# A change to a kernel

A Trainium2 kernel in Tile. Each change is traced through the code before it is run; then its result is given, and at the end why.

## The inputs

From the reference program:

~~~python
D_MODEL = 2048
BATCH = 1
SEQ = 512
DEPTH = 1
MIX_WIDTH = D_MODEL
HG_DK = 128
HG_DV = 128
HG_HEADS = (MIX_WIDTH // 2) // HG_DV
HG_K = HG_HEADS * HG_DK
HG_V = HG_HEADS * HG_DV
GDN_DK = 128
GDN_DV = 128
GDN_HEADS = (MIX_WIDTH - HG_V) // GDN_DV
GDN_K = GDN_HEADS * GDN_DK
GDN_V = GDN_HEADS * GDN_DV
CONV_W = 4
CHUNK = 64
D_FF = 4 * D_MODEL
N_DIR = 2
EPS = 1e-6
IN_SPLITS = (HG_K, HG_K, HG_K, HG_V, HG_V,
             GDN_K, GDN_K, GDN_V, GDN_V,
             N_DIR * GDN_HEADS, N_DIR * GDN_HEADS)
IN_COLS = sum(IN_SPLITS)
kernel_name = "hymba_style_hgrn2_gated_deltanet_encoder_layer"
_first_inputs = setup_inputs
_narrow_inputs = setup_inputs
~~~

The reference program's inputs, by name, type and shape:

~~~text
x: float32 [1, 512, 2048]
norm1_w: float32 [1, 2048]
w_in: float32 [1, 2048, 9248]
hg_lb_logits_fwd: float32 [2, 1024]
hg_lb_logits_bwd: float32 [2, 1024]
hg_norm_w: float32 [1, 128]
gdn_conv_w: float32 [1, 4, 3072]
gdn_a_log: float32 [1, 2, 8]
gdn_dt_bias: float32 [1, 2, 8]
gdn_norm_w: float32 [1, 128]
w_out: float32 [1, 2048, 2048]
norm2_w: float32 [1, 2048]
w_mlp_in: float32 [1, 2048, 8192]
w_mlp_out: float32 [1, 8192, 2048]
final_norm_w: float32 [2048]
~~~

## The kernel

This version passes the check below. Parts that the changes do not touch are left out, as marked.

~~~python
from contextlib import ExitStack
import concourse.bass as bass
from concourse import mybir
from concourse._compat import with_exitstack
from concourse.masks import make_identity
F32 = mybir.dt.float32
F32R = mybir.dt.float32r
I32 = mybir.dt.int32
AF = mybir.ActivationFunctionType
ALU = mybir.AluOpType
AX = mybir.AxisListType
PSUM = bass.MemoryType.PSUM
DRAM = bass.MemoryType.DRAM
P = 128
T = 512
NT = T // P
D = 2048
KT = D // P
FF = 4 * D
HD = 128
NH = 8
EPS = 1e-6
BIG = 1e30
DK_SCALE = HD ** -0.5
HQ, HFF, HFB, HI, HG, GQ, GK, GV, GZ, GB = (i * 1024 for i in range(10))
@with_exitstack
def encoder_layer_kernel(ctx, tc, x, norm1_w, w_in, lb_fwd, lb_bwd, hg_norm_w, conv_w,
# ... lines 28 to 30 left out
    act, dve, pool, pe, sp = nc.scalar, nc.vector, nc.gpsimd, nc.tensor, nc.sync
    x = x[0]
    w_in, w_out, w_mlp_in, w_mlp_out = w_in[0], w_out[0], w_mlp_in[0], w_mlp_out[0]
    out = out[0]
    def show(name, ap):
        if dbg and name in dbg:
            sp.dma_start(dbg[name], ap)
    const = ctx.enter_context(tc.tile_pool(name="const", bufs=1))
    big = ctx.enter_context(tc.tile_pool(name="big", bufs=1))
    wp = ctx.enter_context(tc.tile_pool(name="wp", bufs=1))
    small = ctx.enter_context(tc.tile_pool(name="small", bufs=2))
    psp = ctx.enter_context(tc.tile_pool(name="psp", bufs=2, space=PSUM))
    psm = ctx.enter_context(tc.tile_pool(name="psm", bufs=6, space=PSUM))
    dram = ctx.enter_context(tc.tile_pool(name="dram", bufs=1, space=DRAM))
    RAW_BUFS, HL_BUFS = 3, 3
    SUB_RATE = 1000.0
    def bank(name):
        return psm.tile([P, 512], F32, tag="mx", name=name)
    def pbank(name):
        return psp.tile([P, 512], F32, tag="pj", name=name)
    def split(raw, name):
        wh = wp.tile([P, 1024], F32R, tag="wh", name="wh_" + name, bufs=HL_BUFS)
        wl = wp.tile([P, 1024], F32R, tag="wl", name="wl_" + name, bufs=HL_BUFS)
        act.activation(wh, raw, AF.Copy)
        dve.tensor_tensor(wl, raw, wh.bitcast(F32), ALU.subtract)
        return wh, wl
    def load_cols(w, k0, c0, name):
        with tc.high_priority():
            raw = wp.tile([P, 1024], F32, tag="raw", name="raw_" + name, bufs=RAW_BUFS)
            sp.dma_start(raw.rearrange("p (k c) -> p k c", c=P),
                         w[k0 * P:(k0 + 8) * P, c0:c0 + P].rearrange("(k p) c -> p k c", p=P))
            wh, wl = split(raw, name)
        return wh.rearrange("p (k c) -> p k c", c=P), wl.rearrange("p (k c) -> p k c", c=P)
    def load_rows(w, k0, c0, name):
        with tc.high_priority():
            raw = wp.tile([P, 1024], F32, tag="raw", name="raw_" + name, bufs=RAW_BUFS)
            sp.dma_start(raw.rearrange("p (k c) -> p k c", c=512),
                         w[k0 * P:(k0 + 2) * P, c0:c0 + 512].rearrange("(k p) c -> p k c", p=P))
            wh, wl = split(raw, name)
        return wh.rearrange("p (k c) -> p k c", c=512), wl.rearrange("p (k c) -> p k c", c=512)
    def mm3(ps, ah, al, bh, bl, start, stop):
        pe.matmul(ps, ah, bh, start=start, stop=False)
        pe.matmul(ps, ah, bl, start=False, stop=False)
        return pe.matmul(ps, al, bh, start=False, stop=stop)
    def project(w, c0, rh, rl, name, width=P):
        ps = pbank("pj_" + name)
        for half in range(2):
            if width == P:
                wh, wl = load_cols(w, half * 8, c0, f"{name}_{half}")
            else:
                with tc.high_priority():
                    raw = wp.tile([P, 1024], F32, tag="raw", name=f"raw_{name}_{half}", bufs=RAW_BUFS)
                    rv = raw.rearrange("p (k c) -> p k c", c=P)
                    pool.memset(rv, 0.0)
                    sp.dma_start(rv[:, :, 0:width],
                                 w[half * 1024:(half + 1) * 1024, c0:c0 + width].rearrange("(k p) c -> p k c", p=P))
                    wh, wl = split(raw, f"{name}_{half}")
                wh = wh.rearrange("p (k c) -> p k c", c=P)
                wl = wl.rearrange("p (k c) -> p k c", c=P)
            for quarter in range(2):
                for j in range(quarter * 4, quarter * 4 + 4):
                    k = half * 8 + j
                    mm3(ps, wh[:, j], wl[:, j], rh[:, k], rl[:, k], k == 0, k == KT - 1)
                yield ps
    ident = const.tile([P, P], F32, name="ident")
    make_identity(nc, ident)
    eps_c = const.tile([P, 1], F32, name="eps_c")
    dve.memset(eps_c, EPS)
    mhalf = const.tile([P, 1], F32, name="mhalf")
    dve.memset(mhalf, -0.5)
    phalf = const.tile([P, 1], F32, name="phalf")
    dve.memset(phalf, 0.5)
    vec = const.tile([P, 66], F32, name="vec")
    N1, N2, LBF, LBB, HGN, GDN = 0, 16, 32, 48, 64, 65
    ph1 = ExitStack()
    c1 = ph1.enter_context(tc.tile_pool(name="c1", bufs=1))
    wk = ph1.enter_context(tc.tile_pool(name="wk", bufs=1))
    WK_BUFS = 20
    def work(name):
        return wk.tile([P, 512], F32, tag="w", name=name, bufs=WK_BUFS)
    def v4(ap):
        return ap.rearrange("p (n t) -> p n t", t=P)
    convc = c1.tile([P, 96], F32, name="convc")
    lbc = c1.tile([P, 4, 8], F32, name="lbc")
    def small_vectors():
        rows = work("vrows")
        sp.dma_start(rows[0:16, 0:P], norm1_w[0].rearrange("(k p) -> k p", p=P))
        sp.dma_start(rows[16:32, 0:P], norm2_w[0].rearrange("(k p) -> k p", p=P))
        sp.dma_start(rows[32:48, 0:P], lb_fwd.rearrange("r (k p) -> (r k) p", p=P))
        sp.dma_start(rows[48:64, 0:P], lb_bwd.rearrange("r (k p) -> (r k) p", p=P))
        sp.dma_start(rows[64:65, 0:P], hg_norm_w)
        sp.dma_start(rows[65:66, 0:P], gdn_norm_w)
        sp.dma_start(rows[0:96, P:2 * P], conv_w[0].rearrange("w (k p) -> (w k) p", p=P))
        pv = bank("pvec")
        pe.transpose(out=pv[:, 0:66], in_=rows[0:66, 0:P], identity=ident[0:66, 0:66])
        pe.transpose(out=pv[:, 128:224], in_=rows[0:96, P:2 * P], identity=ident[0:96, 0:96])
        dve.tensor_copy(vec, pv[:, 0:66])
        dve.tensor_copy(convc, pv[:, 128:224])
    def lower_bounds():
        mx = small.tile([P, 8], F32, name="lbmx")
        e0 = small.tile([P, 8], F32, name="lbe0")
        e1 = small.tile([P, 8], F32, name="lbe1")
        for d, base in ((0, LBF), (1, LBB)):
            l0, l1 = vec[:, base:base + 8], vec[:, base + 8:base + 16]
            dve.tensor_tensor(mx, l0, l1, ALU.max)
            dve.tensor_tensor(e0, l0, mx, ALU.subtract)
            dve.tensor_tensor(e1, l1, mx, ALU.subtract)
            act.activation(e0, e0, AF.Exp)
            act.activation(e1, e1, AF.Exp)
            dve.tensor_tensor(e1, e0, e1, ALU.add)
            dve.reciprocal(e1, e1)
            dve.tensor_tensor(lbc[:, 2 * d], e0, e1, ALU.mult)
            dve.tensor_scalar(lbc[:, 2 * d + 1], lbc[:, 2 * d], -1.0, 1.0, ALU.mult, ALU.add)
    hh = big.tile([P, KT, T], F32R, tag="A0", name="hh")
    hl = big.tile([P, KT, T], F32R, tag="A1", name="hl")
    def rms_scale(ss, n, width, name, post=None):
        r = small.tile([P, n], F32, name="rs_" + name, tag=f"rs{n}", bufs=4)
        dve.tensor_scalar(r, ss, 1.0 / width, EPS, ALU.mult, ALU.add)
        pool.tensor_tensor(r, r, mhalf.to_broadcast([P, n]), ALU.pow)
        return r
    def first_norm():
        xs = []
        xb = [big.tile([P, 2, D], F32, tag=tg, name="x_" + tg) for tg in ("B00", "B10")]
        for t in range(NT):
            xt = xb[t // 2][:, t % 2]
            sp.dma_start(xt, x[t * P:(t + 1) * P, :])
            xs.append(xt)
        for t in range(NT):
            ss = small.tile([P, 4], F32, name=f"ss1_{t}", tag="ss1")
            for q in range(4):
                junk = work(f"sq_{t}_{q}")
                act.activation(junk, xs[t][:, q * 512:(q + 1) * 512], AF.Square, accum_out=ss[:, q:q + 1])
            s1 = small.tile([P, 1], F32, name=f"s1_{t}", tag="s1")
            dve.tensor_reduce(s1, ss, AX.X, ALU.add)
            r = rms_scale(s1, 1, D, f"n1_{t}")
            dve.tensor_scalar(xs[t], xs[t], r, None, ALU.mult)
        for k in range(KT):
            ps = bank(f"tr1_{k}")
            for t in range(NT):
                pe.transpose(out=ps[:, t * P:(t + 1) * P], in_=xs[t][:, k * P:(k + 1) * P], identity=ident)
            act.activation(hh[:, k], ps, AF.Copy, scale=vec[:, N1 + k:N1 + k + 1])
            dve.scalar_tensor_tensor(hl[:, k], ps, vec[:, N1 + k:N1 + k + 1], hh[:, k].bitcast(F32),
                                     ALU.mult, ALU.subtract)
    ctx.enter_context(tc.manual_schedule(engines={mybir.EngineType.PE}))
    small_vectors()
    first_norm()
    lower_bounds()
    show("hh", hh.bitcast(F32).rearrange("p k t -> p (k t)"))
    tris = v4(work("tris"))
    up, lo, zero = tris[:, 0], tris[:, 1], tris[:, 2]
    upi = c1.tile([P, P], I32, name="upi")
    loi = c1.tile([P, P], I32, name="loi")
    neg_up = c1.tile([P, P], F32, name="neg_up")
    neg_lo = c1.tile([P, P], F32, name="neg_lo")
    pos_lo = c1.tile([P, P], F32, name="pos_lo")
    rst = c1.tile([P, T], F32, name="rst")
    def tri(dst, src, fill, lower, strict=False):
        s = -1 if lower else 1
        pool.affine_select(dst, src, pattern=[[s, P]], compare_op=ALU.is_gt if strict else ALU.is_ge,
                           fill=fill, base=0, channel_multiplier=-s)
    one = c1.tile([P, P], F32, name="one")
    def masks():
        pool.memset(one, 1.0)
        pool.memset(zero, 0.0)
        tri(up, one, 0.0, False)
        tri(lo, one, 0.0, True)
        dve.tensor_copy(upi, up)
        dve.tensor_copy(loi, lo)
        tri(neg_up, zero, -BIG, False)
        tri(neg_lo, zero, -BIG, True)
        tri(pos_lo, zero, BIG, True)
        pool.memset(rst, 1.0)
        pool.memset(rst[:, 0:T:32], 0.0)
    masks()
    CF64, CF128, WBF, SFX, CB64, CB128, WAB, PFX, TOTF, TOTB = range(10)
    beta = c1.tile([P, NT, 16], F32, name="beta")
    cum = c1.tile([P, 10, NT, 8], F32, name="cum")
    gdec = c1.tile([P, 6, NT, 8], F32, name="gdec")
    EGF, EGB, KSF, KSB, DLF, DLB = range(6)
    gc_rows = dram.tile([16, T], F32, name="gc_rows")
    def decays():
        yield "ba"
        pba = banks_of.pop("ba")
        ba = work("ba")
        act.activation(ba[0:32, :], pba[0:32, :], AF.Copy)
        yield 1
        pn = bank("pban")
        for n in range(NT):
            pe.transpose(out=pn[:, n * 32:(n + 1) * 32], in_=ba[0:32, n * P:(n + 1) * P],
                         identity=ident[0:32, 0:32])
        nat = pn[:, 0:128].rearrange("p (n c) -> p n c", c=32)
        act.activation(beta, nat[:, :, 0:16], AF.Sigmoid)
        dtb = small.tile([P, 16], F32, name="dtb")
        nal = small.tile([P, 16], F32, name="nal")
        sp.dma_start(dtb, dt_bias.rearrange("o d h -> o (d h)").to_broadcast([P, 16]))
        sp.dma_start(nal, a_log.rearrange("o d h -> o (d h)").to_broadcast([P, 16]))
        ebase = small.tile([P, 1], F32, name="ebase")
# ... lines 228 to 230 left out
        t5 = tw[:, 0:5 * 64].rearrange("p (i n c) -> p i n c", i=5, c=16)
        xa, e, s, s2, acc = (t5[:, i] for i in range(5))
        b16 = dtb.unsqueeze(1).to_broadcast([P, NT, 16])
        dve.tensor_tensor(xa, nat[:, :, 16:32], b16, ALU.add)
        dve.tensor_scalar(e, xa, -1.0, None, ALU.mult)
        dve.tensor_tensor(e, e, xa, ALU.min)
        act.activation(e, e, AF.Exp)
        dve.tensor_scalar(s, e, 2.0, None, ALU.add)
        dve.reciprocal(s, s)
        dve.tensor_tensor(s, e, s, ALU.mult)
        dve.tensor_tensor(s2, s, s, ALU.mult)
        dve.tensor_scalar(acc, s2, 1.0 / 17, 1.0 / 15, ALU.mult, ALU.add)
        for c in (13, 11, 9, 7, 5, 3, 1):
            dve.tensor_tensor(acc, acc, s2, ALU.mult)
            dve.tensor_scalar(acc, acc, 1.0 / c, None, ALU.add)
        dve.tensor_tensor(acc, acc, s, ALU.mult)
        dve.tensor_scalar(xa, xa, 0.0, None, ALU.max)
        dve.scalar_tensor_tensor(acc, acc, 2.0, xa, ALU.mult, ALU.add)
        dve.tensor_scalar(nal, nal, -1.0, None, ALU.mult)
        g = c1.tile([P, NT, 16], F32, name="g")
        dve.tensor_tensor(g, acc, nal.unsqueeze(1).to_broadcast([P, NT, 16]), ALU.mult)
        show("beta", beta.rearrange("p n c -> p (n c)"))
        show("g", g.rearrange("p n c -> p (n c)"))
        yield 2
        cw = [work("cm0"), work("cm1")]
        cm = [v4(cw[0])[:, i] for i in range(4)] + [v4(cw[1])[:, i] for i in range(4)]
        upb, lob, wbf, wab, ups, los = cm[:6]
        pool.tensor_copy(upb, up)
        pool.memset(upb[0:64, 64:128], 0.0)
        pool.tensor_copy(lob, lo)
        pool.memset(lob[64:128, 0:64], 0.0)
        tri(los, one, 0.0, True, strict=True)
        tri(ups, one, 0.0, False, strict=True)
# ... lines 264 to 266 left out
        pool.tensor_scalar(wab[64:128, 64:128], ups[64:128, 64:128], -1.0, None, ALU.mult)
        pc = bank("pcum")
        for i, (m, d) in enumerate(((upb, 0), (up, 0), (wbf, 0), (los, 0), (lob, 1), (lo, 1), (wab, 1),
                                    (ups, 1), (one, 0), (one, 1))):
            pe.matmul(pc[:, i * 32:(i + 1) * 32], m, g[:, :, d * 8:(d + 1) * 8], start=True, stop=True)
# ... lines 272 to 274 left out
        for d, m in ((0, upb), (1, lob)):
            pr = bank(f"prow{d}")
            for n in range(NT):
                pe.matmul(pr[0:8, n * P:(n + 1) * P], g[:, n, d * 8:(d + 1) * 8], m, start=True, stop=True)
            rw = work(f"rowsb{d}")
            act.activation(rw[0:8, :], pr[0:8, :], AF.Copy)
            sp.dma_start(gc_rows[d * 8:(d + 1) * 8, :], rw[0:8, :])
        show("cum", cum.rearrange("p i n h -> p (i n h)"))
        yield 0
    def conv_silu(ps, ch, name):
        y = work("cv_" + name)
        w = [convc[:, 24 * j + ch:24 * j + ch + 1] for j in range(4)]
        act.activation(y, ps, AF.Copy, scale=w[2])
        dve.scalar_tensor_tensor(y[:, 2:T], ps[:, 0:T - 2], w[0], y[:, 2:T], ALU.mult, ALU.add)
        dve.scalar_tensor_tensor(y[:, 1:T], ps[:, 0:T - 1], w[1], y[:, 1:T], ALU.mult, ALU.add)
        dve.scalar_tensor_tensor(y[:, 0:T - 1], ps[:, 1:T], w[3], y[:, 0:T - 1], ALU.mult, ALU.add)
        act.activation(y, y, AF.Silu)
        return y
    k_sp = dram.tile([NH, P, T], F32, name="k_sp")
    m_sp = dram.tile([P, 64, 64], F32, name="m_sp")
    c_sp = dram.tile([2, NH, NT, 64, 64], F32, name="c_sp")
    x_sp = dram.tile([P, 64, 64], F32, name="x_sp")
    xt_sp = dram.tile([P, 64, 64], F32, name="xt_sp")
    ccol = c1.tile([P, 2, NT, 8], F32, name="ccol")
    ssk = c1.tile([P, NT, 8], F32, name="ssk")
    def bcast_rows(d, h, name):
        gb = work(name)
        sp.dma_start(gb, gc_rows[d * 8 + h:d * 8 + h + 1, :].to_broadcast([P, T]))
        return gb
    def decay_matrix(gb, wa, wb, mask, sign, h):
        for n in range(NT):
            for half, w in ((0, wa), (1, wb)):
                c = n * P + half * 64
                dve.scalar_tensor_tensor(gb[:, c:c + 64], gb[:, c:c + 64], cum[:, w, n, h:h + 1],
                                         mask[:, half * 64:half * 64 + 64], ALU.subtract, ALU.add)
        act.activation(gb, gb, AF.Exp, scale=sign)
    def delta_first(h):
        yield f"gk{h}"
        k = conv_silu(banks_of.pop(f"gk{h}"), NH + h, f"k{h}")
        sp.dma_start(k_sp[h], k)
        gbs = [bcast_rows(d, h, f"gb1_{d}_{h}") for d in range(2)]
        decay_matrix(gbs[0], CF128, CF64, pos_lo, -1.0, h)
        decay_matrix(gbs[1], WAB, CB64, neg_lo, 1.0, h)
        yield 2
        G = bank(f"G{h}")
        for n in range(NT):
            c = slice(n * P, (n + 1) * P)
            pe.matmul(G[:, c], k[:, c], k[:, c], start=True, stop=True)
        junk = work(f"junk{h}")
        for n in range(NT):
            c = slice(n * P, (n + 1) * P)
            dve.scalar_tensor_tensor(junk[:, c], G[:, c], 1.0, ident, ALU.mult, ALU.mult,
                                     accum_out=ssk[:, n, h:h + 1])
        rk2 = small.tile([P, NT], F32, name=f"rk2_{h}", tag="rk2")
        dve.tensor_scalar(rk2, ssk[:, :, h], EPS, None, ALU.add)
        dve.reciprocal(rk2, rk2)
        nck = small.tile([P, 2, NT], F32, name=f"nck_{h}", tag="nck")
        for d in range(2):
            dve.tensor_tensor(ccol[:, d, :, h], beta[:, :, d * 8 + h], rk2, ALU.mult)
            dve.tensor_scalar(nck[:, d], ccol[:, d, :, h], -1.0, None, ALU.mult)
        for d in range(2):
            gb = gbs[d]
            for n in range(NT):
                c = slice(n * P, (n + 1) * P)
                dve.scalar_tensor_tensor(gb[:, c], G[:, c], nck[:, d, n:n + 1], gb[:, c], ALU.mult, ALU.mult)
            p0 = d * 64 + h * 8
            g4 = v4(gb)
            for a in range(2):
                r = slice(a * 64, a * 64 + 64)
                sp.dma_start(m_sp[p0 + a:p0 + 8:2].rearrange("n r c -> r n c"), g4[r, :, r])
            sp.dma_start(c_sp[d, h].rearrange("n r c -> r n c"), g4[64:128, :, 0:64])
        yield 0
    def substitution():
        Y = big.tile([P, 64, 64], F32, tag="B10", name="Y")
        prod = wk.tile([P, 1024], F32, name="prod")
        with tc.high_priority():
            sp.dma_start(Y[0:64], m_sp[0:64])
            sp.dma_start(Y[64:128], m_sp[64:128])
# ... lines 353 to 361 left out
        for q in range(8):
            xt = work(f"xt{q}")
            xv = xt.rearrange("p (c r) -> p c r", r=64)
            act.activation(xv, Y[:, :, q * 8:(q + 1) * 8].rearrange("p r c -> p c r"), AF.Copy)
            sp.dma_start(xt_sp[:, q * 8:(q + 1) * 8, :], xv)
        yield 0
    mixh = big.tile([P, NH, T], F32, tag="B00", name="mixh")
    def head_norm(o, qcol, wcol, dst, name):
        o4 = v4(o)
        ss = small.tile([P, NT], F32, name="oss_" + name, tag="oss")
        on = work("on_" + name)
        for n in range(NT):
            act.activation(v4(on)[:, n], o4[:, n], AF.Square, accum_out=ss[:, n:n + 1])
        r = small.tile([P, NT], F32, name="orr_" + name, tag="orr")
        if qcol is None:
            dve.tensor_scalar(r, ss, DK_SCALE * DK_SCALE / HD, EPS, ALU.mult, ALU.add)
            pool.tensor_tensor(r, r, mhalf.to_broadcast([P, NT]), ALU.pow)
            dve.tensor_scalar(r, r, DK_SCALE, None, ALU.mult)
        else:
            dve.tensor_tensor(r, qcol, qcol, ALU.mult)
            dve.tensor_tensor(r, r, ss, ALU.mult)
            dve.tensor_scalar(r, r, 1.0 / HD, EPS, ALU.mult, ALU.add)
            pool.tensor_tensor(r, r, mhalf.to_broadcast([P, NT]), ALU.pow)
            dve.tensor_tensor(r, r, qcol, ALU.mult)
        dve.tensor_tensor(v4(on), o4, r.unsqueeze(2).to_broadcast([P, NT, P]), ALU.mult)
        yield 3
        act.activation(dst, transpose4(on, "on_" + name), AF.Copy, scale=wcol)
    def transpose4(src, name):
        pt = bank("tr_" + name)
        for n in range(NT):
            pe.transpose(out=pt[:, n * P:(n + 1) * P], in_=src[:, n * P:(n + 1) * P], identity=ident)
        return pt
    amf = c1.tile([P, NT, P], F32, name="amf")
    amb = c1.tile([P, NT, P], F32, name="amb")
    pool.memset(amf, 0.0)
    pool.memset(amb, 0.0)
    def b32(ap):
        return ap.rearrange("p (b j) -> p b j", j=32)
    def pairs(ap, j):
        return ap.rearrange("p (m two j) -> p m two j", two=2, j=j)
    class Direction:
        pass
    def hgrn_gates(h, d, pf, q):
        lbv, oml = lbc[:, 2 * d, h:h + 1], lbc[:, 2 * d + 1, h:h + 1]
        s1, s2 = work(f"s1_{d}_{h}"), work(f"s2_{d}_{h}")
        act.activation(s1, pf, AF.Sigmoid)
        act.activation(s2, pf, AF.Sigmoid, scale=-1.0)
        act.activation(s1, s1, AF.Ln, scale=oml, bias=lbv)
        c, cr, cl = work(f"c_{d}_{h}"), work(f"cr_{d}_{h}"), work(f"cl_{d}_{h}")
        if d == 0:
            dve.tensor_tensor_scan(c, rst, s1, 0.0, ALU.mult, ALU.add)
        else:
            dve.tensor_tensor_scan(c[:, ::-1], rst, s1[:, ::-1], 0.0, ALU.mult, ALU.add)
        ref = 15 if d == 0 else 16
        last = 31 if d == 0 else 0
        c32 = b32(c)
        dve.tensor_tensor(b32(cr), c32, c32[:, :, ref:ref + 1].to_broadcast([P, 16, 32]), ALU.subtract)
        dve.tensor_tensor(b32(cl), c32, c32[:, :, last:last + 1].to_broadcast([P, 16, 32]), ALU.subtract)
        r = Direction()
        r.d = d
        r.first, r.second = (0, 1) if d == 0 else (1, 0)
        r.dl32 = small.tile([P, 16], F32, name=f"dl32_{d}_{h}", tag="dl32", bufs=4)
        act.activation(s1, cr, AF.Exp)
        act.activation(cr, cr, AF.Exp, scale=-1.0)
        act.activation(cl, cl, AF.Exp, scale=-1.0)
# ... lines 427 to 432 left out
        r.qp, r.kp, r.qi, r.ks = s1, cr, c, cl
        return r
    def hgrn_extend(h, r, size, dl, name):
        n = T // (2 * size)
        dl2 = dl.rearrange("p (m two) -> p m two", two=2)
        qv, kv = pairs(r.qi, size), pairs(r.ks, size)
        dve.tensor_tensor(qv[:, :, r.second], qv[:, :, r.second],
                          dl2[:, :, r.first:r.first + 1].to_broadcast([P, n, size]), ALU.mult)
        dve.tensor_tensor(kv[:, :, r.first], kv[:, :, r.first],
                          dl2[:, :, r.second:r.second + 1].to_broadcast([P, n, size]), ALU.mult)
        out_dl = small.tile([P, n], F32, name=f"{name}_{r.d}_{h}", tag=name, bufs=4)
        dve.tensor_tensor(out_dl, dl2[:, :, 0], dl2[:, :, 1], ALU.mult)
        return out_dl
    def hgrn_scores_32(h, r):
        r.A = bank(f"A_{r.d}_{h}")
        for n in range(NT):
            b = n * P
            pe.matmul(r.A[:, b:b + P], r.kp[:, b:b + P], r.qp[:, b:b + P], start=True, stop=True)
            for a in range(2):
                s0, t0 = 64 * a + 32 * r.first, 64 * a + 32 * r.second
                pe.matmul(r.A[s0:s0 + 32, b + t0:b + t0 + 32], r.ks[:, b + s0:b + s0 + 32],
                          r.qi[:, b + t0:b + t0 + 32], start=True, stop=True)
        r.dl64 = hgrn_extend(h, r, 32, r.dl32, "dl64")
    def hgrn_scores_64(h, r):
        s0, t0 = 64 * r.first, 64 * r.second
        for n in range(NT):
            b = n * P
            pe.matmul(r.A[s0:s0 + 64, b + t0:b + t0 + 64], r.ks[:, b + s0:b + s0 + 64],
                      r.qi[:, b + t0:b + t0 + 64], start=True, stop=True)
        dve.copy_predicated((amf, amb)[r.d], (upi, loi)[r.d].unsqueeze(1).to_broadcast([P, NT, P]), v4(r.A))
        r.dl128 = hgrn_extend(h, r, 64, r.dl64, "dl128")
    def hgrn_states(h, r, v):
        KV = bank(f"KV_{r.d}_{h}")
# ... lines 466 to 478 left out
    def hgrn_keys(h, r):
        kps = transpose4(r.ks, f"ks_{r.d}_{h}")
        r.kn = work(f"kn_{r.d}_{h}")
        act.activation(r.kn, kps, AF.Copy)
# ... lines 483 to 509 left out
        at = work(f"at{h}")
# ... lines 511 to 528 left out
    def delta_second(h):
        k = work(f"kr{h}")
        sp.dma_start(k, k_sp[h])
        tf = wk.tile([P, NT, P], F32, name=f"tf{h}", tag="tf", bufs=2)
        tb = wk.tile([P, NT, P], F32, name=f"tb{h}", tag="tb", bufs=2)
        pool.memset(tf[64:128, :, 0:64], 0.0)
        pool.memset(tb[0:64, :, 64:128], 0.0)
        ex = wk.tile([P, NT, 64], F32, name=f"ex{h}", tag="ex", bufs=1)
        cc = wk.tile([P, 2, NT, 64], F32, name=f"cc{h}", tag="cc", bufs=1)
# ... lines 538 to 565 left out
        cols = small.tile([P, 6, NT], F32, name=f"cols{h}", tag="cols")
# ... lines 567 to 583 left out
        vT = conv_silu(banks_of.pop(f"gv{h}"), 2 * NH + h, f"v{h}")
        Pt = bank(f"Pt{h}")
        for n in range(NT):
            c = slice(n * P, (n + 1) * P)
# ... lines 588 to 590 left out
        q2 = work(f"q2{h}")
        act.activation(q2, q, AF.Square)
        yield 2
        pss = bank(f"pss{h}")
        for n in range(NT):
            pe.matmul(pss[:, n:n + 1], q2[:, n * P:(n + 1) * P], one[:, 0:1], start=True, stop=True)
# ... lines 597 to 603 left out
        yield 1
        o = bank(f"go{h}")
        stb = [bank(f"st{d}_{h}") for d in range(2)]
        oi = [work(f"oi{d}_{h}") for d in range(2)]
        S = [None, None]
        for i in range(NT):
            R, V, cs = [None, None], [None, None], [None, None]
            for d in range(2):
                n = i if d == 0 else NT - 1 - i
                c = cs[d] = slice(n * P, (n + 1) * P)
                st, rv = stb[d], (rvf, rvb)[d]
# ... lines 615 to 619 left out
                R[d] = wk.tile([P, P], F32, name=f"R{d}_{i}_{h}", tag="R", bufs=3)
                dve.scalar_tensor_tensor(R[d], st[:, 0:128], (cef, ceb)[d][:, n:n + 1], rv[:, c],
                                         ALU.mult, ALU.add)
                act.activation(oi[d][:, c], st[:, 128:256], AF.Copy,
                               scale=gdec[:, (EGF, EGB)[d], n, h:h + 1])
            if i > 0:
                yield 1
            for d in range(2):
                n = i if d == 0 else NT - 1 - i
                pe.matmul(stb[d][:, 256:384], (tf, tb)[d][:, n], R[d], start=True, stop=True)
                V[d] = wk.tile([P, P], F32, name=f"V{d}_{i}_{h}", tag="V", bufs=3)
                act.activation(V[d], stb[d][:, 256:384], AF.Copy, scale=1.0 if d == 0 else cb[:, n:n + 1])
            yield 1
            if i < NT - 1:
                for d in range(2):
                    n = i if d == 0 else NT - 1 - i
                    st = stb[d]
                    pe.matmul(st[:, 384:512], (ksf, ksb)[d][:, cs[d]], V[d], start=True, stop=True)
                    Sn = wk.tile([P, P], F32, name=f"S{d}_{i}_{h}", tag="S", bufs=5)
                    if i == 0:
                        dve.tensor_copy(Sn, st[:, 384:512])
                    else:
                        dve.scalar_tensor_tensor(Sn, S[d], gdec[:, (DLF, DLB)[d], n, h:h + 1], st[:, 384:512],
                                                 ALU.mult, ALU.add)
                    S[d] = Sn
            for d in range(2):
                pe.matmul(o[:, cs[d]], (df, db)[d][:, cs[d]], V[d], start=(i == 0 and d == 0), stop=True,
                          skip_group_check=True)
            if i < NT - 1:
                yield 1
        osb = work(f"osb{h}")
        dve.tensor_tensor(osb[:, 128:512], o[:, 128:512], oi[0][:, 128:512], ALU.add)
        act.activation(osb[:, 0:128], o[:, 0:128], AF.Copy)
        dve.tensor_tensor(osb[:, 0:384], osb[:, 0:384], oi[1][:, 0:384], ALU.add)
        yield from head_norm(osb, rq, vec[:, GDN:GDN + 1], mix["g"][:, h], f"gd{h}")
        yield 0
    def gate(name, dst):
        yield name
        pz = banks_of.pop(name)
        s = work("gt_" + name)
        act.activation(s, pz, AF.Silu)
        yield ("head", name)
        dve.tensor_tensor(dst(), dst(), s, ALU.mult)
        yield 0
    banks_of, done, mix = {}, set(), {}
    running = []
    class Job:
        def __init__(self, gen, name):
            self.gen, self.name, self.wait, self.need = gen, name, 0, None
        def step(self):
            if self.need is not None:
                if self.need not in done:
                    return True
                self.need = None
            elif self.wait > 0:
                self.wait -= 1
                if self.wait > 0:
                    return True
            y = next(self.gen, None)
            if y is None or y == 0:
                done.add(("end", self.name))
                return False
            if isinstance(y, int):
                self.wait = y
            else:
                self.need = y if isinstance(y, str) else ("end", GATED[y[1]])
                if self.need in done:
                    return self.step()
            return True
    def advance():
        for job in list(running):
            if not job.step():
                running.remove(job)
    def start(gen, name):
        job = Job(gen, name)
        running.append(job)
        if not job.step():
            running.remove(job)
    def column_tile(name, c0, width=P):
        for i, ps in enumerate(project(w_in, c0, hh, hl, name, width)):
            if i == 3:
                banks_of[name] = ps
                done.add(name)
            if steps_after is not None:
                steps_after()
            advance()
    GATED = {}
    for h in range(NH):
        GATED[f"gg{h}"] = f"hgrn{h}"
        GATED[f"gz{h}"] = f"delta{h}"
    steps_after = None
    start(decays(), "decays")
    column_tile("ba", GB, 32)
    for h in range(NH):
        start(delta_first(h), f"first{h}")
        column_tile(f"gk{h}", GK + h * P)
    sub = substitution()
    budget = [0.0]
    def substitute():
        budget[0] += SUB_RATE
        while budget[0] > 0:
            c = next(sub, None)
            if c is None:
                return
            budget[0] -= c
    for h in range(NH):
        start(hgrn_head(h), f"hgrn{h}")
        for nm, c0 in (("hq", HQ), ("hff", HFF), ("hfb", HFB), ("hi", HI)):
            column_tile(f"{nm}{h}", c0 + h * P)
            if h == 0 and nm == "hq":
                steps_after = substitute
    for _ in sub:
        pass
    steps_after = None
    mix["g"] = big.tile([P, NH, T], F32, tag="B10", name="mixg")
    gates = [(f"gg{h}", HG + h * P, lambda h=h: mixh[:, h]) for h in range(NH)]
    gates += [(f"gz{h}", GZ + h * P, lambda h=h: mix["g"][:, h]) for h in range(NH)]
    LATE = 5
    def one_gate():
        nm, c0, dst = gates.pop(0)
        start(gate(nm, dst), nm)
        column_tile(nm, c0)
    early = len(gates) - LATE
    for h in range(NH):
        start(delta_second(h), f"delta{h}")
        column_tile(f"gq{h}", GQ + h * P)
        column_tile(f"gv{h}", GV + h * P)
        while early > 0 and len(gates) - LATE > early * (NH - 1 - h) // NH:
            one_gate()
    while gates:
        one_gate()
    while running:
        advance()
    show("oh", mixh.rearrange("p k t -> p (k t)"))
    show("og", mix["g"].rearrange("p k t -> p (k t)"))
    mh = big.tile([P, KT, T], F32R, tag="A0", name="mh")
    ml = big.tile([P, KT, T], F32R, tag="A1", name="ml")
    for k in range(KT):
        src = mixh[:, k] if k < NH else mix["g"][:, k - NH]
        act.activation(mh[:, k], src, AF.Copy)
        dve.tensor_tensor(ml[:, k], src, mh[:, k].bitcast(F32), ALU.subtract)
    ph1.close()
    ph2 = ctx.enter_context(tc.tile_pool(name="ph2", bufs=1))
    h2h = ph2.tile([P, KT, T], F32R, name="h2h")
    h2l = ph2.tile([P, KT, T], F32R, name="h2l")
    x2 = [big.tile([P, 2, D], F32, tag=tg, name="x2_" + tg) for tg in ("B00", "B10")]
    def x2v(t, g):
        return x2[t // 2][:, t % 2, g * 512:(g + 1) * 512]
    ss2 = const.tile([P, NT, 4], F32, name="ss2")
    ss3 = const.tile([P, NT, 4], F32, name="ss3")
    r2 = const.tile([P, NT], F32, name="r2")
    def h2_tiles(g):
        for j in range(4):
            k = g * 4 + j
            pt = bank(f"tr2_{k}")
            for t in range(NT):
                pe.transpose(out=pt[:, t * P:(t + 1) * P], in_=x2v(t, g)[:, j * P:(j + 1) * P], identity=ident)
            act.activation(h2h[:, k], pt, AF.Copy, scale=vec[:, N2 + k:N2 + k + 1])
            dve.scalar_tensor_tensor(h2l[:, k], pt, vec[:, N2 + k:N2 + k + 1], h2h[:, k].bitcast(F32),
                                     ALU.mult, ALU.subtract)
    for g in range(4):
        banks = [bank(f"wo_{g}_{t}") for t in range(NT)]
        for kk in range(KT // 2):
            wh, wl = load_rows(w_out, kk * 2, g * 512, f"wo{g}_{kk}")
            for j in range(2):
                k = kk * 2 + j
                for t in range(NT):
                    mm3(banks[t], mh[:, k, t * P:(t + 1) * P], ml[:, k, t * P:(t + 1) * P], wh[:, j], wl[:, j],
                        k == 0, k == KT - 1)
            if g > 0 and kk == 1:
                h2_tiles(g - 1)
        for t in range(NT):
            xr = ph2.tile([P, 512], F32, tag="xr", name=f"xr_{g}_{t}", bufs=2)
            sp.dma_start(xr, x[t * P:(t + 1) * P, g * 512:(g + 1) * 512])
            dve.tensor_tensor(x2v(t, g), xr, banks[t], ALU.add)
            jk = ph2.tile([P, 512], F32, tag="xr", name=f"jk_{g}_{t}", bufs=2)
            act.activation(jk, x2v(t, g), AF.Square, accum_out=ss2[:, t, g:g + 1])
    for t in range(NT):
        show(f"x2_{t}", x2[t // 2][:, t % 2])
    dve.tensor_reduce(r2, ss2, AX.X, ALU.add)
    dve.tensor_scalar(r2, r2, 1.0 / D, EPS, ALU.mult, ALU.add)
    dve.reciprocal(r2, r2)
    FB = 8
    NB = FF // (FB * P)
    def hidden(hid, f, pa, name):
        rl = ph2.tile([P, T], F32, tag="rl", name="rl" + name, bufs=2)
        act.activation(rl, pa, AF.Relu)
        dve.tensor_tensor(rl, rl, rl, ALU.mult)
        act.activation(hid[:, 0, f], rl, AF.Copy)
        dve.tensor_tensor(hid[:, 1, f], rl, hid[:, 0, f].bitcast(F32), ALU.subtract)
    def finish(fb, g, t, ps):
        dve.scalar_tensor_tensor(x2v(t, g), ps, r2[:, t:t + 1], x2v(t, g), ALU.mult, ALU.add)
        if fb == NB - 1:
            jk = ph2.tile([P, 512], F32, tag="xr", name=f"jk3_{g}_{t}", bufs=2)
            act.activation(jk, x2v(t, g), AF.Square, accum_out=ss3[:, t, g:g + 1])
    def last_norm(t):
        s3 = small.tile([P, 1], F32, name=f"s3_{t}", tag="s3")
        dve.tensor_reduce(s3, ss3[:, t], AX.X, ALU.add)
        r = rms_scale(s3, 1, D, f"n3_{t}")
        for i in range(2):
            xv = x2[t // 2][:, t % 2, i * 1024:(i + 1) * 1024]
            dve.scalar_tensor_tensor(xv, xv, r, fw[i], ALU.mult, ALU.mult)
            sp.dma_start(out[t * P:(t + 1) * P, i * 1024:(i + 1) * 1024], xv)
    def hid_mm(ps, hid, f, t, wh, wl):
        c = slice(t * P, (t + 1) * P)
        mm3(ps, hid[:, 0, f, c], hid[:, 1, f, c], wh, wl, f == 0, f == FB - 1)
    for fb in range(NB):
        hid = big.tile([P, 2, FB, T], F32R, tag=f"A{fb % 2}", name=f"hid{fb}")
        tiles = [project(w_mlp_in, (fb * FB + f) * P, h2h, h2l, f"mi{fb}_{f}") for f in range(FB)]
        if fb == 0:
            for _ in range(3):
                next(tiles[0])
            h2_tiles(3)
            for _ in range(2):
                next(tiles[1])
        for f in range(FB):
            for pa in tiles[f]:
                pass
            hidden(hid, f, pa, f"{fb}_{f}")
        for g in range(4):
            if fb == NB - 1 and g == 3:
                break
            banks = [bank(f"mo{fb}_{g}_{t}") for t in range(NT)]
            for kk in range(FB // 2):
                wh, wl = load_rows(w_mlp_out, fb * FB + kk * 2, g * 512, f"mo{fb}_{g}_{kk}")
                for j in range(2):
                    for t in range(NT):
                        hid_mm(banks[t], hid, kk * 2 + j, t, wh[:, j], wl[:, j])
            for t in range(NT):
                finish(fb, g, t, banks[t])
    wlast = big.tile([P, 2, FB, 512], F32R, tag=f"A{NB % 2}", name="wlast")
    for kk in range(FB // 2):
        k0 = (NB - 1) * FB + kk * 2
        raw = wp.tile([P, 1024], F32, tag="raw", name=f"raw_last{kk}", bufs=RAW_BUFS)
        sp.dma_start(raw.rearrange("p (k c) -> p k c", c=512),
                     w_mlp_out[k0 * P:(k0 + 2) * P, 1536:2048].rearrange("(k p) c -> p k c", p=P))
        dst = wlast[:, :, kk * 2:kk * 2 + 2].rearrange("p s k c -> p s (k c)")
        act.activation(dst[:, 0], raw, AF.Copy)
        dve.tensor_tensor(dst[:, 1], raw, dst[:, 0].bitcast(F32), ALU.subtract)
    fw = [wp.tile([P, 1024], F32, tag="raw", name=f"fw{i}", bufs=RAW_BUFS) for i in range(2)]
    for i in range(2):
        sp.dma_start(fw[i], final_norm_w[i * 1024:(i + 1) * 1024].unsqueeze(0).to_broadcast([P, 1024]))
    for t in range(NT):
        ps = bank(f"last{t}")
        for f in range(FB):
            hid_mm(ps, hid, f, t, wlast[:, 0, f], wlast[:, 1, f])
        finish(NB - 1, 3, t, ps)
        last_norm(t)
_INS = ['x', 'norm1_w', 'w_in', 'hg_lb_logits_fwd', 'hg_lb_logits_bwd', 'hg_norm_w', 'gdn_conv_w',
        'gdn_a_log', 'gdn_dt_bias', 'gdn_norm_w', 'w_out', 'norm2_w', 'w_mlp_in', 'w_mlp_out', 'final_norm_w']
_OUTS = [((1, 512, 2048), 'float32')]
def kernel(**inputs):
# ... lines 872 to 878 left out
    for name in _INS:
        a = _np.ascontiguousarray(inputs[name])
        arrays[f"in_{name}_dram"] = a
        args.append(nc.dram_tensor(f"in_{name}_dram", a.shape, _mybir.dt.from_np(a.dtype), kind="ExternalInput").ap())
    for i, (shape, dtype) in enumerate(_OUTS):
        dt = _mybir.dt.from_np(_np.dtype(dtype))
        args.append(nc.dram_tensor(f"out_{i}_dram", shape, dt, kind="ExternalOutput").ap())
    with _tile.TileContext(nc) as tc:
        encoder_layer_kernel(tc, *args)
    r = _run(nc, [arrays], core_ids=[0])
    got = tuple(r.results[0][f"out_{i}_dram"] for i in range(len(_OUTS)))
    return got[0]
~~~

## The check

Each version is built for the chip and then run in the instruction-level simulator with its race detector on. The run must end, and the outputs must be finite and agree with the reference within bounds. A version can fail by a data race, a semaphore race, a deadlock, NaN or inf, wrong values, a read of memory that it has not written, or a refusal by the build. The simulator fills memory that was never written with NaN and refuses most reads of bytes that still belong to an earlier tile. Tile gives a tile its slot at its first write; tiles of one tag take their slots in the order in which the code first writes them, while other ready work may be reordered; a deadlock over slots is found when the kernel is built.

## Change 1, to the kernel above

~~~diff
--- before.py
+++ after.py
@@ -43,7 +43,7 @@
     psm = ctx.enter_context(tc.tile_pool(name="psm", bufs=6, space=PSUM))
     dram = ctx.enter_context(tc.tile_pool(name="dram", bufs=1, space=DRAM))
     RAW_BUFS, HL_BUFS = 3, 3
-    SUB_RATE = 1000.0
+    SUB_RATE = 800.0
     def bank(name):
         return psm.tile([P, 512], F32, tag="mx", name=name)
     def pbank(name):
@@ -72,7 +72,7 @@
         pe.matmul(ps, ah, bh, start=start, stop=False)
         pe.matmul(ps, ah, bl, start=False, stop=False)
         return pe.matmul(ps, al, bh, start=False, stop=stop)
-    def project(w, c0, rh, rl, name, width=P):
+    def project(w, c0, rh, rl, name, width=P, between=None):
         ps = pbank("pj_" + name)
         for half in range(2):
             if width == P:
@@ -90,8 +90,16 @@
             for quarter in range(2):
                 for j in range(quarter * 4, quarter * 4 + 4):
                     k = half * 8 + j
+                    if between is not None:
+                        between(k)
                     mm3(ps, wh[:, j], wl[:, j], rh[:, k], rl[:, k], k == 0, k == KT - 1)
                 yield ps
+    x_in = [big.tile([P, 2, D], F32, tag=tg, name="x_" + tg) for tg in ("B00", "B10")]
+    xs = [x_in[t // 2][:, t % 2] for t in range(NT)]
+    with tc.high_priority():
+        for t in range(NT):
+            for i in range(2):
+                sp.dma_start(xs[t][:, i * 1024:(i + 1) * 1024], x[t * P:(t + 1) * P, i * 1024:(i + 1) * 1024])
     ident = const.tile([P, P], F32, name="ident")
     make_identity(nc, ident)
     eps_c = const.tile([P, 1], F32, name="eps_c")
@@ -148,34 +156,33 @@
         dve.tensor_scalar(r, ss, 1.0 / width, EPS, ALU.mult, ALU.add)
         pool.tensor_tensor(r, r, mhalf.to_broadcast([P, n]), ALU.pow)
         return r
-    def first_norm():
-        xs = []
-        xb = [big.tile([P, 2, D], F32, tag=tg, name="x_" + tg) for tg in ("B00", "B10")]
-        for t in range(NT):
-            xt = xb[t // 2][:, t % 2]
-            sp.dma_start(xt, x[t * P:(t + 1) * P, :])
-            xs.append(xt)
+    def row_norms():
         for t in range(NT):
             ss = small.tile([P, 4], F32, name=f"ss1_{t}", tag="ss1")
             for q in range(4):
                 junk = work(f"sq_{t}_{q}")
-                act.activation(junk, xs[t][:, q * 512:(q + 1) * 512], AF.Square, accum_out=ss[:, q:q + 1])
+                xq = xs[t][:, q * 512:(q + 1) * 512]
+                if q % 2 == 0:
+                    act.activation(junk, xq, AF.Square, accum_out=ss[:, q:q + 1])
+                else:
+                    dve.scalar_tensor_tensor(junk, xq, 1.0, xq, ALU.mult, ALU.mult, accum_out=ss[:, q:q + 1])
             s1 = small.tile([P, 1], F32, name=f"s1_{t}", tag="s1")
             dve.tensor_reduce(s1, ss, AX.X, ALU.add)
             r = rms_scale(s1, 1, D, f"n1_{t}")
             dve.tensor_scalar(xs[t], xs[t], r, None, ALU.mult)
-        for k in range(KT):
-            ps = bank(f"tr1_{k}")
-            for t in range(NT):
+    def h_transposes(ks):
+        bs = [bank(f"tr1_{k}") for k in ks]
+        for t in range(NT):
+            for k, ps in zip(ks, bs):
                 pe.transpose(out=ps[:, t * P:(t + 1) * P], in_=xs[t][:, k * P:(k + 1) * P], identity=ident)
+        for k, ps in zip(ks, bs):
             act.activation(hh[:, k], ps, AF.Copy, scale=vec[:, N1 + k:N1 + k + 1])
             dve.scalar_tensor_tensor(hl[:, k], ps, vec[:, N1 + k:N1 + k + 1], hh[:, k].bitcast(F32),
                                      ALU.mult, ALU.subtract)
     ctx.enter_context(tc.manual_schedule(engines={mybir.EngineType.PE}))
-    small_vectors()
-    first_norm()
-    lower_bounds()
-    show("hh", hh.bitcast(F32).rearrange("p k t -> p (k t)"))
+    with tc.high_priority():
+        small_vectors()
+        row_norms()
     tris = v4(work("tris"))
     up, lo, zero = tris[:, 0], tris[:, 1], tris[:, 2]
     upi = c1.tile([P, P], I32, name="upi")
@@ -239,11 +246,10 @@
         dve.reciprocal(s, s)
         dve.tensor_tensor(s, e, s, ALU.mult)
         dve.tensor_tensor(s2, s, s, ALU.mult)
-        dve.tensor_scalar(acc, s2, 1.0 / 17, 1.0 / 15, ALU.mult, ALU.add)
-        for c in (13, 11, 9, 7, 5, 3, 1):
-            dve.tensor_tensor(acc, acc, s2, ALU.mult)
-            dve.tensor_scalar(acc, acc, 1.0 / c, None, ALU.add)
-        dve.tensor_tensor(acc, acc, s, ALU.mult)
+        dve.tensor_scalar(acc, s2, 1.0 / 17, None, ALU.mult)
+        for c in (15, 13, 11, 9, 7, 5, 3):
+            dve.scalar_tensor_tensor(acc, acc, 1.0 / c, s2, ALU.add, ALU.mult)
+        dve.scalar_tensor_tensor(acc, acc, 1.0, s, ALU.add, ALU.mult)
         dve.tensor_scalar(xa, xa, 0.0, None, ALU.max)
         dve.scalar_tensor_tensor(acc, acc, 2.0, xa, ALU.mult, ALU.add)
         dve.tensor_scalar(nal, nal, -1.0, None, ALU.mult)
@@ -251,7 +257,7 @@
         dve.tensor_tensor(g, acc, nal.unsqueeze(1).to_broadcast([P, NT, 16]), ALU.mult)
         show("beta", beta.rearrange("p n c -> p (n c)"))
         show("g", g.rearrange("p n c -> p (n c)"))
-        yield 2
+        yield 4
         cw = [work("cm0"), work("cm1")]
         cm = [v4(cw[0])[:, i] for i in range(4)] + [v4(cw[1])[:, i] for i in range(4)]
         upb, lob, wbf, wab, ups, los = cm[:6]
@@ -312,6 +318,7 @@
         yield f"gk{h}"
         k = conv_silu(banks_of.pop(f"gk{h}"), NH + h, f"k{h}")
         sp.dma_start(k_sp[h], k)
+        yield ("decays",)
         gbs = [bcast_rows(d, h, f"gb1_{d}_{h}") for d in range(2)]
         decay_matrix(gbs[0], CF128, CF64, pos_lo, -1.0, h)
         decay_matrix(gbs[1], WAB, CB64, neg_lo, 1.0, h)
@@ -682,7 +689,7 @@
             if isinstance(y, int):
                 self.wait = y
             else:
-                self.need = y if isinstance(y, str) else ("end", GATED[y[1]])
+                self.need = y if isinstance(y, str) else ("end", GATED[y[1]] if len(y) == 2 else y[0])
                 if self.need in done:
                     return self.step()
             return True
@@ -695,8 +702,8 @@
         running.append(job)
         if not job.step():
             running.remove(job)
-    def column_tile(name, c0, width=P):
-        for i, ps in enumerate(project(w_in, c0, hh, hl, name, width)):
+    def column_tile(name, c0, width=P, between=None):
+        for i, ps in enumerate(project(w_in, c0, hh, hl, name, width, between)):
             if i == 3:
                 banks_of[name] = ps
                 done.add(name)
@@ -709,7 +716,11 @@
         GATED[f"gz{h}"] = f"delta{h}"
     steps_after = None
     start(decays(), "decays")
-    column_tile("ba", GB, 32)
+    with tc.high_priority():
+        h_transposes(range(0, 6))
+    column_tile("ba", GB, 32, lambda k: h_transposes([k + 5]) if 0 < k < 11 else None)
+    lower_bounds()
+    show("hh", hh.bitcast(F32).rearrange("p k t -> p (k t)"))
     for h in range(NH):
         start(delta_first(h), f"first{h}")
         column_tile(f"gk{h}", GK + h * P)
@@ -768,15 +779,18 @@
     ss2 = const.tile([P, NT, 4], F32, name="ss2")
     ss3 = const.tile([P, NT, 4], F32, name="ss3")
     r2 = const.tile([P, NT], F32, name="r2")
-    def h2_tiles(g):
-        for j in range(4):
-            k = g * 4 + j
-            pt = bank(f"tr2_{k}")
-            for t in range(NT):
-                pe.transpose(out=pt[:, t * P:(t + 1) * P], in_=x2v(t, g)[:, j * P:(j + 1) * P], identity=ident)
-            act.activation(h2h[:, k], pt, AF.Copy, scale=vec[:, N2 + k:N2 + k + 1])
-            dve.scalar_tensor_tensor(h2l[:, k], pt, vec[:, N2 + k:N2 + k + 1], h2h[:, k].bitcast(F32),
-                                     ALU.mult, ALU.subtract)
+    def h2_tile(k):
+        g, j = k // 4, k % 4
+        pt = (pbank if k < 12 else bank)(f"tr2_{k}")
+        for t in range(NT):
+            pe.transpose(out=pt[:, t * P:(t + 1) * P], in_=x2v(t, g)[:, j * P:(j + 1) * P], identity=ident)
+        act.activation(h2h[:, k], pt, AF.Copy, scale=vec[:, N2 + k:N2 + k + 1])
+        dve.scalar_tensor_tensor(h2l[:, k], pt, vec[:, N2 + k:N2 + k + 1], h2h[:, k].bitcast(F32),
+                                 ALU.mult, ALU.subtract)
+    for t in range(NT):
+        for i in range(2):
+            sp.dma_start(x2[t // 2][:, t % 2, i * 1024:(i + 1) * 1024],
+                         x[t * P:(t + 1) * P, i * 1024:(i + 1) * 1024])
     for g in range(4):
         banks = [bank(f"wo_{g}_{t}") for t in range(NT)]
         for kk in range(KT // 2):
@@ -786,12 +800,10 @@
                 for t in range(NT):
                     mm3(banks[t], mh[:, k, t * P:(t + 1) * P], ml[:, k, t * P:(t + 1) * P], wh[:, j], wl[:, j],
                         k == 0, k == KT - 1)
-            if g > 0 and kk == 1:
-                h2_tiles(g - 1)
+            if g > 0 and kk % 2 == 1:
+                h2_tile((g - 1) * 4 + kk // 2)
         for t in range(NT):
-            xr = ph2.tile([P, 512], F32, tag="xr", name=f"xr_{g}_{t}", bufs=2)
-            sp.dma_start(xr, x[t * P:(t + 1) * P, g * 512:(g + 1) * 512])
-            dve.tensor_tensor(x2v(t, g), xr, banks[t], ALU.add)
+            dve.tensor_tensor(x2v(t, g), x2v(t, g), banks[t], ALU.add)
             jk = ph2.tile([P, 512], F32, tag="xr", name=f"jk_{g}_{t}", bufs=2)
             act.activation(jk, x2v(t, g), AF.Square, accum_out=ss2[:, t, g:g + 1])
     for t in range(NT):
@@ -829,9 +841,11 @@
         if fb == 0:
             for _ in range(3):
                 next(tiles[0])
-            h2_tiles(3)
-            for _ in range(2):
-                next(tiles[1])
+            h2_tile(12)
+            next(tiles[1])
+            for k in (13, 14, 15):
+                h2_tile(k)
+            next(tiles[1])
         for f in range(FB):
             for pa in tiles[f]:
                 pass
~~~

### Trace

1. The hunks, in order.
 - `SUB_RATE` goes from 1000 to 800: pacing of `substitution` only.
 - `project` gains `between`, called with k before each `mm3`.
 - `x_in` takes tags B00 and B10 earlier; eight half-row DMAs load it at high priority.
 - `first_norm` is split into `row_norms` (squares on ScalarE and VectorE, into `ss`) and `h_transposes(ks)` (psm banks, `hh`, `hl`).
 - `lower_bounds` moves behind the `ba` tile.
 - The polynomial in `decays` is rewritten; its `yield 2` becomes `yield 4`.
 - `delta_first` gains `yield ("decays",)`; `Job.step` decodes a tuple of length 1.
 - `column_tile` passes `between` on; six transposes precede `ba` and ten run inside it.
 - `h2_tiles(g)` becomes `h2_tile(k)`, in pj banks for k < 12.
 - `x2` is preloaded with x by DMA; the `xr` loads go and the residual add is in place.
 - The fb 0 interleave is rearranged.

2. Does `x_in` cover everything read? For t = 0 the DMAs write columns 0:1024 and 1024:2048 of rows 0:128; for t = 3 they write `x_in[1][:, 1]` from rows 384:512. All four `xs[t]` are fully written before `row_norms` reads them.
 The tile() call of `mixh` (tag B00) now precedes the last reads of `xs` in the code. A slot is taken at first write, though. `mixh` is written by the hgrn and gate jobs, and `Y` (B10) from `hff0` on, both traced after transpose 15. The slot release depends on all accessors of `x_in`, so no overwrite occurs.

3. Are the norms legal and right? `dve.scalar_tensor_tensor(junk, xq, 1.0, xq, ALU.mult, ALU.mult, accum_out=ss[:, q:q + 1])` gives (x·1)·x summed along the row, the form that `junk` in `delta_first` also relies on. Both SBUF inputs start on partition 0, so the two-quadrant hang described by the Trainium skill's "VectorE: DVE Perf Modes" does not arise.
 Columns 0 and 2 of `ss` come from ScalarE, 1 and 3 from VectorE; `tensor_reduce` reads the tile after all four, with Tile's waits. `mhalf` is set earlier. This closes.

4. Is each `hh[:, k]` ready for the `ba` matmuls? Before `ba`, `h_transposes(range(0, 6))` writes 0..5. `between` fires for 0 < k < 11: k = 1 writes tile 6, k = 5 writes 10, k = 10 writes 15. At matmul k the code has already written tiles through min(k + 5, 15). At k = 15 all sixteen exist, and later tiles `gk0` onward read the complete set. Every write precedes its read in the code, so Tile orders it.

5. Can the banks deadlock with PE in program order? psm has six slots: `pvec` takes one, `tr1_0`..`tr1_4` the others, and `tr1_5` needs the `pvec` slot. That slot frees after the copies into `vec` and `convc`, which need only earlier PE work.
 The t-outer loop needs all six open at once; exactly six exist. `tr1_6` waits for `tr1_0`, whose evacuations `act.activation(hh[:, k], ...)` and the `hl` line need `vec` and the transposes already issued. No evacuation waits on later PE work.
 The open accumulation of `ba` sits in a pj bank. The skill page on PSUM says a clearing matmul clears bits over its own 2 KiB bank; transposes in psm banks therefore leave that sum alone. After the last t, each `ps` is a full 512 columns.

6. Weight slots: could the high-priority splits of `gk0` run ahead and block `hl`? `raw`, `wh` and `wl` have three slots each. A fourth split needs a release by matmuls, which need `hl`; `hl` needs no weight slot. The chain has no cycle.

7. The moved `lower_bounds` writes `lbc`. The printed reader is `hgrn_gates`, started only after all `gk` tiles. `vec` is written long before. Parts of `hgrn_gates` are left out, but its printed read comes after. Closed.

8. Polynomial. Old: acc = s2/17 + 1/15, then seven rounds acc·s2 + 1/c ending at c = 1, then times s. New: acc = s2/17, then (acc + 1/c)·s2 for 15 down to 3, then (acc + 1)·s. Expanded at the end, both are s·(1 + s2·(1/3 + s2·(1/5 + ...))). Seven constants plus the final 1 match the eight old constants 1/15..1/1. Only rounding differs.

9. Does `yield 4` let `delta_first(0)` read `gc_rows` or `cum` too early? By quarters: at `ba` q3, `decays` resumes and yields 1. At `gk0` q0 it runs the gate maths and yields 4. At q1, q2, q3 the wait becomes 3, 2, 1. At `gk1` q0 it reaches 0 and the rest runs, writing `cum` and `gc_rows`; it then ends.
 `first0` resumes at `gk0` q3, one quarter before that, so the old order would have read unwritten rows. The new `yield ("decays",)` comes before `bcast_rows`.
 The expression parses as `("end", (GATED[y[1]] if len(y) == 2 else y[0]))`, giving ("end", "decays"). `done.add(("end", self.name))` adds the same tuple, as the job is started under "decays". `y == 0` and `isinstance(y, int)` are false for it. At `gk1` q0 `decays` stands first in `running`, finishes, and `first0` then goes on. For h = 1 and later the need is already met and `step` recurses once, clearing `need`. The suspicion closes.

10. Work slots meanwhile: `tris`, `cm0`, `cm1`, two `rowsb`, k0 and two `gb` are under 20. The delay holds `k0` one quarter more; the pj bank is still read immediately by `conv_silu`.

11. Substitution. `first7` resumes at `gk7` q3, skips the met need, yields 2 and ends at `hq0` q1. `steps_after` is set after `hq0`, so the first `substitute()` is at `hff0` q0, after all `m_sp` stores in the code. A lower rate only spreads the steps; `for _ in sub: pass` finishes the rest before `mixg` and `delta_second`. Its inner lines are partly left out, but their order is unchanged.

12. Phase 2 preload. The `x2` DMAs are the first writes in B00 and B10, so they wait for `mixh` and `mixg`, last read by the `mh`/`ml` copies, which need nothing from `x2`. They cover every column of every t before `dve.tensor_tensor(x2v(t, g), x2v(t, g), banks[t], ALU.add)`. That has one PSUM input and an identical in/out region. The `xr` tag keeps only `jk` tiles; no reader of an `xr` load is left.

13. `h2_tile` indices. For g = 1..3 and kk = 1, 3, 5, 7, kk // 2 is 0..3, so k runs 0..3, 4..7, 8..11. It reads `x2v(t, g - 1)`, finished in the previous g. Each occupies one of two pj banks and is evacuated without later PE work. The four `wo` banks stay apart in psm.
 In fb 0 the three steps of `tiles[0]` use k = 0..11, all written. Then 12 is written, `tiles[1]` uses k = 0..3, then 13..15 follow, and `tiles[1]` uses 4..7. The last quarter of `tiles[0]` reads 12..15 afterwards. The two open tiles hold both pj banks while 12..15 use psm, as `pbank if k < 12 else bank` selects. Weight slots needed at that point are three: two halves of tile 0 and one of tile 1.

14. Weighing: no fault was found. The riskiest access is the `gc_rows` read in `delta_first(0)`, closed by `yield ("decays",)` with the matching `done` entry; next is the six-bank opening, closed by the independent evacuation of `pvec`. The forecast is that the version passes, with residual risk in omitted lines and scheduler pressure.

Verdict before the run: it passes the check (chance of passing: 88 in 100).

### Result

The version passed the check.

## Why change 1 passed

A near version deadlocked:

~~~text
DeadlockException: Deadlock detected!
Tile wh_mi0_2_0_10019 (needed by I-10021, InstActivation from kernel.py::54) is waiting for a slot of tag 'wh' of pool 'wp' (bufs=3); all of that tag's slots are held by wh_mi0_0_1_9889, wh_mi0_1_0_9915, wh_mi0_1_1_9983.
Tile raw_mi0_3_1_10113 (needed by I-10114, InstDMACopy from kernel.py::60) is waiting for a slot of tag 'raw' of pool 'wp' (bufs=3); all of that tag's slots are held by raw_mi0_2_0_10017, raw_mi0_2_1_10047, raw_mi0_3_0_10083.
Tile tr2_13_9931 (needed by I-9932, InstMatmult from kernel.py::786) is waiting for a slot of tag 'pj' of pool 'psp' (bufs=2); all of that tag's slots are held by pj_mi0_0_9856, pj_mi0_1_9912.
[cut]
~~~

From that version to this one:

~~~diff
--- before.py
+++ after.py
@@ -782,5 +782,5 @@
     def h2_tile(k):
         g, j = k // 4, k % 4
-        pt = pbank(f"tr2_{k}")
+        pt = (pbank if k < 12 else bank)(f"tr2_{k}")
         for t in range(NT):
             pe.transpose(out=pt[:, t * P:(t + 1) * P], in_=x2v(t, g)[:, j * P:(j + 1) * P], identity=ident)
~~~

The tightest place is the interleave at fb 0. `for _ in range(3): next(tiles[0])` leaves `pj_mi0_0` open with k = 12..15 still to come, and the first `next(tiles[1])` opens `pj_mi0_1`. `psp` has `bufs=2`, so the pj tag is then full. Both groups finish only in the later `for pa in tiles[f]` loop, and PE follows the written order under `tc.manual_schedule`.

The near version put `h2_tile(13)` in `pbank` too. The message shows it: `tr2_13_9931` waits on tag 'pj', whose slots are held by `pj_mi0_0_9856` and `pj_mi0_1_9912`. Neither can be released before PE passes that transpose, so the wait closes on itself. The full `wh` and `raw` tags are likely knock-on: prefetched splits wait for matmuls behind the same transpose.

`pt = (pbank if k < 12 else bank)(f"tr2_{k}")` sends 12..15 to `psm`. The `wo` banks there are evacuated into `x2` without later PE work, and the `mo` banks come later. For k < 12 pj is safe, because no projection is open during the `w_out` loop. The deciding rule, two slots per tag held until the last access, comes from the code and the message.

On a chip. No chip run of this version is shown, and a pass in the simulator leaves that open.

The trace in hindsight. The forecast was right. Step 13 decided it, naming the same line and the two occupied pj banks.

Two statements in step 13 are false. "two halves of tile 0 and one of tile 1": tile 0's first half covers k = 0..7 and is already consumed, so only two weight slots are needed, tile 0's second half and tile 1's first. The message's three holders are one half of tile 0 and two of tile 1. "hold both pj banks while 12..15 use psm": at 12 only `pj_mi0_0` is open; both are held from 13 on.

Step 10's slot total rests partly on left-out lines. The pass settles the six-bank opening of step 5, at the build, and, for the simulator, the `gc_rows` order of step 9.

To carry over. When transposes are moved between the steps of accumulation groups that stay open, count the open groups against that PSUM tag's `bufs` at each insertion point in PE order. A new tile must not need a slot that only later PE work releases.
